# A change to a kernel

A Trainium2 kernel in raw Bass for eight cores. Each change is traced through the code before it is run; then its result is given, and at the end why.

## The inputs

From the reference program:

~~~python
D_MODEL = 1024
BATCH = 8
SEQ = 2048
DEPTH = 2
N_A_LAYERS = DEPTH // 2
N_B_LAYERS = DEPTH - N_A_LAYERS
HEAD_DIM = 64
RWKV_HEADS = D_MODEL // HEAD_DIM
DECAY_LORA = 64
AAA_LORA = 64
GATE_LORA = 160
ATTN_HEADS = D_MODEL // HEAD_DIM
KV_HEADS = 4
GROUP = ATTN_HEADS // KV_HEADS
WINDOW = 128
BLOCK = 128
D_FF = 2816
CONV_WIDTH = 3
RMS_EPS = 1e-6
GN_EPS = 64e-5
NEG_INF = -1e30
def setup_inputs(seed: int = 0) -> dict:
    key = jax.random.key(seed)
    ks = jax.random.split(key, 27)
    nrm = lambda k, shape, scale: jax.random.normal(k, shape, jnp.float32) * scale
    D, NA, NB = D_MODEL, N_A_LAYERS, N_B_LAYERS
    return {
        'x': nrm(ks[0], (BATCH, SEQ, D), 1.0),
        'norm_g': 1.0 + nrm(ks[1], (DEPTH, 4, D), 0.05),
        'mu': jax.random.uniform(ks[2], (NA, 6, D), jnp.float32),
        'w_rkv': nrm(ks[3], (NA, 3, D, D), D ** -0.5),
        'w_decay0': jax.random.uniform(ks[4], (NA, D), jnp.float32, -6.5, -1.5),
        'w_decay1': nrm(ks[5], (NA, D, DECAY_LORA), D ** -0.5),
        'w_decay2': nrm(ks[6], (NA, DECAY_LORA, D), 0.1 * DECAY_LORA ** -0.5),
        'a0': nrm(ks[7], (NA, D), 0.1),
        'a1': nrm(ks[8], (NA, D, AAA_LORA), D ** -0.5),
        'a2': nrm(ks[9], (NA, AAA_LORA, D), 0.5 * AAA_LORA ** -0.5),
        'g1': nrm(ks[10], (NA, D, GATE_LORA), D ** -0.5),
        'g2': nrm(ks[11], (NA, GATE_LORA, D), GATE_LORA ** -0.5),
        'k_k': 0.85 + nrm(ks[12], (NA, D), 0.05),
        'k_a': 1.0 + nrm(ks[13], (NA, D), 0.05),
        'r_k': nrm(ks[14], (NA, RWKV_HEADS, HEAD_DIM), 0.1),
        'gn_g': 1.0 + nrm(ks[15], (NA, D), 0.05),
        'gn_b': nrm(ks[16], (NA, D), 0.01),
        'w_o_rwkv': nrm(ks[17], (NA, D, D), D ** -0.5),
        'kv_g': 1.0 + nrm(ks[18], (D,), 0.05),
        'w_kv': nrm(ks[19], (D, 2 * KV_HEADS * HEAD_DIM), D ** -0.5),
        'w_q': nrm(ks[20], (NB, D, ATTN_HEADS * HEAD_DIM), D ** -0.5),
        'sinks': nrm(ks[21], (NB, ATTN_HEADS), 0.5),
        'w_o_attn': nrm(ks[22], (NB, ATTN_HEADS * HEAD_DIM, D), (ATTN_HEADS * HEAD_DIM) ** -0.5),
        'w_up': nrm(ks[23], (DEPTH, D, 2 * D_FF), D ** -0.5),
        'conv_w': nrm(ks[24], (DEPTH, CONV_WIDTH, 2 * D_FF), CONV_WIDTH ** -0.5),
        'conv_b': nrm(ks[25], (DEPTH, 2 * D_FF), 0.01),
        'w_down': nrm(ks[26], (DEPTH, D_FF, D), D_FF ** -0.5),
    }
~~~

## The kernel

This version passes the check below. Parts that the changes do not touch are left out, as marked.

~~~python
import numpy as np
import concourse.bass as bass
import concourse.mybir as mybir
from contextlib import ExitStack
from concourse.bass_utils import run_bass_kernel_spmd
F32 = mybir.dt.float32
BF16 = mybir.dt.bfloat16
AF = mybir.ActivationFunctionType
ALU = mybir.AluOpType
AX = mybir.AxisListType
T, D, DFF = 2048, 1024, 2816
NCST = 1352
# ... lines 13 to 856 left out
def tail(k):
# ... lines 858 to 943 left out
    def pe(e, w):
        def pre_stat(l, tg):
            w.wait_ge(a_fln, 4 * l + tg - 1)
            if l == 0 and tg == 2:
                w.wait_ge(a_zl, 4)
            if l == 1:
                w.wait_ge(a_pln, 3 if tg < 2 else 4)
                w.wait_ge(a_wo, 24 if tg < 2 else 32)
            for c in range(8):
                w.wait_ge(a_fsq, squared(l, tg) + c + 1)
                ins = e.matmul(k.bank(6 + tg % 2), k.onesb, sqs(l, tg, c), start=c == 0, stop=c == 7)
            ins.then_inc(p_fss, 1)
# ... lines 956 to 997 left out
        def down_stat(l, hf, oc, lo=0, hi=2):
# ... lines 999 to 1056 left out
                w.wait_ge(a_vv, min(2 * p + 6, 8))
                if p >= 2:
                    w.wait_ge(a_qq, 12)
                    w.wait_ge(a_pln, p)
            elif oc == 1:
                w.wait_ge(v_qq, min(5 * (p + 2) + 1, 20))
                w.wait_ge(a_wo, 8 * p)
            else:
                w.wait_ge(a_wo, 8 * p + oc - 1)
            for kk in range(8):
                ins = e.matmul(k.bank(6 + oc % 2), wo[:, kk, oc * 128:(oc + 1) * 128], oT[:, kk, :], start=kk == 0, stop=kk == 7)
            ins.then_inc(p_wo, 1)
        def post_stat(p):
            w.wait_ge(a_wo, 8 * p + 7)
            for c in range(8):
                w.wait_ge(g_osq, 8 * p + c + 1)
                ins = e.matmul(k.bank(6), k.onesb, sq[c], start=c == 0, stop=c == 7)
            ins.then_inc(p_post, 1)
        def scores(i):
            b, u, tg = i // 4, i % 4, i // 16
            w.wait_ge(a_P, i - 1)
            w.wait_ge(v_kk, 2 * tg + 2)
            w.wait_ge(a_qq, 3 * tg + 3)
            w.wait_ge(v_qq, 5 * tg + 5)
            w.wait_ge(g_ini, 1)
            w.wait_ge(v_ini, 3)
            banks = [S[i % 2][:, x * 512:(x + 1) * 512].rearrange("p (h s) -> p h s", h=2) for x in range(2)]
            for x in range(2):
                e.matmul(banks[x], k.identb, (amask0 if b == 0 else amask).unsqueeze(1).to_broadcast([128, 2, 256]), start=True, stop=False)
                e.matmul(banks[x][:, :, 0:1], k.onesb, skz[:, 4 * u + x:4 * u + x + 3:2].unsqueeze(2), start=False, stop=False)
            for j in range(2):
                for x in range(2):
                    sl = slice(x * 64, x * 64 + 64)
                    ins = e.matmul(banks[x][:, j, 1:256], qT[tg % 2][sl, 2 * u + j, (b % 4) * 128:(b % 4 + 1) * 128],
                                   kT[sl, u // 2, b * 128 + 1:(b + 2) * 128], start=False, stop=j == 1)
            ins.then_inc(p_sc, 1)
        def turn_p(i):
            w.wait_ge(a_P, i + 1)
            w.wait_ge(v_PT, i)
            for hh in range(4):
                for j in range(2):
                    ins = e.transpose(k.bankb(BPT, (hh * 2 + j) * 128, (hh * 2 + j + 1) * 128), Pb[i % 2][:, hh, j * 128:(j + 1) * 128], k.identb)
            ins.then_inc(p_PT, 1)
        def weighted(i):
            b, u = i // 4, i % 4
            w.wait_ge(v_PT, i + 1)
            w.wait_ge(v_o, i)
            w.wait_ge(a_oT, i // 4)
            w.wait_ge(a_vv, min(2 * (b // 4) + 2, 8))
            w.wait_ge(g_vz, 2 * (b // 4) + 2)
            for hh in range(4):
                x, j = hh // 2, hh % 2
                kv = (u // 2) * 2 + x
                out = k.bank(BO, (2 * j + x) * 65, (2 * j + x + 1) * 65)
                e.matmul(out, PT[i % 2][:, hh, 0, :], vz[:, (b - 1) % 10, kv, :], start=True, stop=False)
                ins = e.matmul(out, PT[i % 2][:, hh, 1, :], vt[:, b % 10, kv, :], start=False, stop=True)
            ins.then_inc(p_o, 1)
        def turn_o(b):
            w.wait_ge(v_o, 4 * b + 4)
            for c in range(8):
                ins = e.transpose(k.bankb(BO, c * 128, (c + 1) * 128), otok[b % 2][:, c * 128:(c + 1) * 128], k.identb)
            ins.then_inc(p_oT, 1)
        def z_out(q):
            tg, oc = q // 8, q % 8
            w.wait_ge(d_wo, 16)
            if q >= 4:
                w.wait_ge(v_zc if q % 2 == 0 else a_zc, q // 2 - 1)
            for kk in range(8):
                ins = e.matmul(k.bank(q % 4), wz[:, kk, oc * 128:(oc + 1) * 128], zT[:, kk, tg * 512:(tg + 1) * 512],
                               start=kk == 0, stop=kk == 7)
            ins.then_inc(p_zo, 1)
        def z_stat(q):
            tg, oc = q // 8, q % 8
            w.wait_ge(a_zl, tg - 1)
            if tg == 3:
                w.wait_ge(a_fln, 1)
            w.wait_ge(a_zq, q + 1)
            e.matmul(k.bank(zbank(tg)), k.onesb, zsq[q % 2], start=oc == 0, stop=oc == 7).then_inc(p_zs, 1)
        def layer(l):
            for hf in range(2):
                for n in range(44):
                    up(l, hf, n)
                    if l == 1 and hf == 0 and n == 0: post_stat(3)
                    if hf == 0 and n in (18, 26): pre_stat(l, 2 + (n - 18) // 8)
                    if hf == 1 and n == 0: down_stat(l, 0, 7)
                for oc in range(8):
                    down(l, hf, oc)
                    if 0 < oc < 7 or oc == 7 and hf == 0: down_stat(l, hf, oc - 1)
                    if l == 0 and hf == 1 and oc == 5: att_stat(0)
        for q in range(32):
            z_out(q)
            if q >= 3: z_stat(q - 3)
            if q == 23: pre_stat(0, 0)
        z_stat(29)
        z_stat(30)
        pre_stat(0, 1)
        z_stat(31)
        layer(0)
        att_keys(0, 0)
        down_stat(0, 1, 7, 1, 2)
        att_keys(0, 1)
        for j in range(2):
            att_values(0, j)
        for c in range(8):
            att_queries(0, c)
        att_stat(1)
        for s in range(NB + 3):
            t, l = s // 16, s % 16
            if s < NB: scores(s)
            if s % 4 == 2 and s >= 6: turn_o((s - 6) // 4)
            if 1 <= s <= NB: turn_p(s - 1)
            if 2 <= s <= NB + 1: weighted(s - 2)
            if t < 3:
                if l == (2 if t == 0 else 0):
                    att_keys(t + 1, 0)
                    att_keys(t + 1, 1)
                if l == (3 if t == 0 else 1):
                    att_values(t + 1, 0)
                    att_values(t + 1, 1)
                    att_queries(t + 1, 0)
            if 1 <= t <= 3 and 2 <= l <= 5:
                out_proj(t - 1, 2 * l - 4)
                out_proj(t - 1, 2 * l - 3)
            if 1 <= t <= 3 and l == 7: post_stat(t - 1)
            if t < 3 and 7 <= l <= 13: att_queries(t + 1, l - 6)
            if t < 2 and l == 14: att_stat(t + 2)
            if s == NB - 7: pre_stat(1, 0)
            if s == NB: pre_stat(1, 1)
        for oc in range(8):
            out_proj(3, oc)
        layer(1)
        down_stat(1, 1, 7, 1, 2)
    def act(e, w):
        def pre_square(l, tg, c):
            if l == 0:
                w.wait_ge(v_zx, 8 * tg + c + 1)
                if tg >= 2:
                    w.wait_ge(p_zo, 32)
            else:
                w.wait_ge(v_xx, 8 * tg + 8)
                w.wait_ge(p_vv, 8)
                w.wait_ge(p_qq, 32)
                if tg >= 2:
                    w.wait_ge(p_wo, 32)
            e.activation(sqs(l, tg, c), X(tg, c), AF.Square).then_inc(a_fsq, 1)
        def pre_rstd(l, tg):
            w.wait_ge(p_fss, 4 * l + tg + 1)
            if l == 0:
                w.wait_ge(g_zn, 32 if tg >= 2 else 0)
                w.wait_ge(v_fh, 8 * (tg - 1))
            else:
                w.wait_ge(v_hh, 32)
                w.wait_ge(v_fh, 32 + 8 * min(tg, 2))
            e.activation(rr(l, tg), k.bank(6 + tg % 2), AF.Ln, bias=k.eps_rms, scale=1.0 / D).then_inc(a_fln, 1)
            w.wait_ge(a_fln, 4 * l + tg + 1)
            e.activation(rr(l, tg), rr(l, tg), AF.Exp, scale=-0.5).then_inc(a_frs, 1)
        def bias(l, hf, n):
            H = 2 * l + hf
            N, ch = 44 * H + n, chan(n)
            w.wait_ge(g_G, 22 * H + n // 2 - 1)
            if l == 0 and hf == 0:
                w.wait_ge(v_zx, 16)
            w.wait_ge(p_up, N + 1)
            e.activation(cv[n % 4], pair(hf, n), AF.Identity, bias=cb(l, ch), scale=cw(l, 2, ch)).then_inc(a_cv, 1)
        def gelu(l, hf, n):
            H = 2 * l + hf
            w.wait_ge(v_cv, 44 * H + n + 1)
# ... lines 1224 to 1226 left out
            w.wait_ge(v_do, q + 1)
            w.wait_ge(p_ds, q - 3)
            e.activation(osq[q % 4], O(hf, oc, g), AF.Square).then_inc(a_dq, 1)
        def down_rstd(l, hf, g):
            H = 2 * l + hf
            w.wait_ge(p_ds, 16 * H + 15 + g)
            w.wait_ge(v_fh, 32 * l + 32)
            w.wait_ge(g_dm, 16 * H)
            e.activation(r[g], k.bank(6 + g), AF.Ln, bias=k.eps_rms, scale=1.0 / D).then_inc(a_dl, 1)
            w.wait_ge(a_dl, 2 * H + g + 1)
            e.activation(r[g], r[g], AF.Exp, scale=-0.5).then_inc(a_dr, 1)
        def att_norm(n):
            w.wait_ge(p_pre, n + 1)
            w.wait_ge(v_hh, 8 * n)
            w.wait_ge(a_stg, 24)
            e.activation(rs, k.bank(bk6(n)), AF.Ln, bias=k.eps_rms, scale=1.0 / D).then_inc(a_ln, 1)
            w.wait_ge(a_ln, n + 1)
            e.activation(rs, rs, AF.Exp, scale=-0.5).then_inc(a_rs, 1)
        def post_norm(p):
            w.wait_ge(p_post, p + 1)
            w.wait_ge(g_or, 8 * p)
            e.activation(pr, k.bank(6), AF.Ln, bias=k.eps_rms, scale=1.0 / D).then_inc(a_pln, 1)
            w.wait_ge(a_pln, p + 1)
            e.activation(pr, pr, AF.Exp, scale=-0.5).then_inc(a_pr, 1)
        def att_values(n, j):
            b = (4 * n + 2 * j) % 10
            w.wait_ge(p_vv, 2 * n + j + 1)
            w.wait_ge(p_o, 16 * n + 8 * j - 32)
            w.wait_ge(g_vz, 2 * n + j - 4)
            e.activation(vt[:, b:b + 2, :, 0:64], k.bank(bk6(n) + 1 - j).rearrange("p (b h f) -> p b h f", b=2, h=4), AF.Copy).then_inc(a_vv, 1)
        def att_queries(n, c):
            w.wait_ge(p_qq, 8 * n + c + 1)
            w.wait_ge(p_sc, 16 * n - 16)
            if n == 1 and c >= 4:
                w.wait_ge(g_dm, 32)
            e.activation(qT[n % 2][:, c, :], k.bank(bk6(n)), AF.Copy, scale=0.125).then_inc(a_qq, 1)
        def softmax(i):
            w.wait_ge(v_mx, i + 1)
            w.wait_ge(p_PT, i - 1)
            for hh in range(4):
                ins = e.activation(Pb[i % 2][:, hh, :], S[i % 2][:, hh * 256:(hh + 1) * 256], AF.Exp, bias=nm[i % 4][:, hh:hh + 1])
            ins.then_inc(a_P, 1)
        def out_copy(p, oc):
            w.wait_ge(p_wo, 8 * p + oc + 1)
            w.wait_ge(v_xx, 8 * p)
            w.wait_ge(v_dx, 32)
            e.activation(o[:, oc, :], k.bank(6 + oc % 2), AF.Copy).then_inc(a_wo, 1)
        def turn_o(b):
            w.wait_ge(p_oT, b + 1)
            w.wait_ge(p_wo, 8 * (b // 4))
            e.activation(oT[:, :, (b % 4) * 128:(b % 4 + 1) * 128], k.bankb(BO).rearrange("p (c t) -> p c t", c=8), AF.Copy).then_inc(a_oT, 1)
        def stage(i):
            w.wait_ge(d_stg[i % 2], 16 * (i // 2 + 1))
            if i < 16:
                w.wait_ge(v_dx, 16)
                out, gain = wq[:, i // 2, (i % 2) * 512:(i % 2 + 1) * 512], k.pcol(4, i // 2)
            else:
                w.wait_ge(g_G, 44)
                out, gain = wkv[:, i - 16, :], k.pcol(21, i - 16)
            e.activation(out, stg[i % 2], AF.Copy, scale=gain).then_inc(a_stg, 1)
        def z_copy(q):
            w.wait_ge(p_zo, q + 1)
            if q >= 24:
                w.wait_ge(v_zx, q - 23)
            e.activation(yo[q // 8][q % 8], k.bank(q % 4), AF.Copy).then_inc(a_zc, 1)
        def z_square(q):
            if q % 2 == 0:
                w.wait_ge(v_zc, q // 2 + 1)
            else:
                w.wait_ge(a_zc, q // 2 + 1)
            w.wait_ge(p_zs, q - 1)
            e.activation(zsq[q % 2], yo[q // 8][q % 8], AF.Square).then_inc(a_zq, 1)
        def z_rstd(tg):
            w.wait_ge(p_zs, 8 * tg + 8)
            w.wait_ge(g_zn, 8 * tg)
            e.activation(zr, k.bank(zbank(tg)), AF.Ln, bias=k.eps_rms, scale=1.0 / D).then_inc(a_zl, 1)
            w.wait_ge(a_zl, tg + 1)
            e.activation(zr, zr, AF.Exp, scale=-0.5).then_inc(a_zr, 1)
        def layer(l):
            for hf in range(2):
# ... lines 1307 to 1313 stand in the diff
                        down_rstd(l, 0, 0)
                        down_rstd(l, 0, 1)
                    if l == 0 and hf == 1 and 26 <= n < 42: stage(n - 26)
                    if n % 2 == 1: gelu(l, hf, n - 1)
                for oc in range(8):
                    if l == 0 and hf == 1 and oc < 4:
                        stage(16 + 2 * oc)
                        stage(17 + 2 * oc)
                    for g in range(2):
                        down_square(l, hf, oc, g)
                    if l == 0 and hf == 1 and oc == 5: att_norm(0)
            down_rstd(l, 1, 0)
            down_rstd(l, 1, 1)
        for q in range(32):
            if q % 2 == 1: z_copy(q)
            z_square(q)
            if q in (10, 18, 26): z_rstd(q // 8 - 1)
            if 13 <= q < 21: pre_square(0, 0, q - 13)
            if q == 25: pre_rstd(0, 0)
            if q >= 24: pre_square(0, 1, q - 24)
        pre_rstd(0, 1)
        layer(0)
        for j in range(2):
            att_values(0, j)
        for c in (2, 4, 6):
            att_queries(0, c)
        att_norm(1)
        for s in range(NB + 3):
            t, l = s // 16, s % 16
            if s % 4 == 2 and s >= 6: turn_o((s - 6) // 4)
            if s < NB: softmax(s)
            if 1 <= t <= 3 and 2 <= l <= 5:
                out_copy(t - 1, 2 * l - 4)
                out_copy(t - 1, 2 * l - 3)
            if t < 3:
                if l == (3 if t == 0 else 1):
                    att_values(t + 1, 0)
                    att_values(t + 1, 1)
                if l in (8, 10, 12): att_queries(t + 1, l - 6)
            if 1 <= t <= 3 and l == 7: post_norm(t - 1)
            if t < 2 and l == 14: att_norm(t + 2)
            if t == 3: pre_square(1, l // 8, l % 8)
            if s == NB - 6: pre_rstd(1, 0)
            if s == NB + 1: pre_rstd(1, 1)
        for oc in range(8):
            out_copy(3, oc)
        layer(1)
    def dve(e, w):
        def scaled(l, tg, c):
            w.wait_ge(a_frs, 4 * l + tg + 1)
            if l == 1:
                w.wait_ge(p_qq, 32)
                if tg >= 2:
                    w.wait_ge(p_wo, 32)
            elif tg >= 2:
                w.wait_ge(p_zo, 32)
            e.scalar_tensor_tensor(hF[tg // 2][:, c, (tg % 2) * 512:(tg % 2 + 1) * 512], X(tg, c), k.pcol(4 * l + 2, c), rr(l, tg),
                                   ALU.mult, ALU.mult).then_inc(v_fh, 1)
        def conv(l, hf, n):
            H = 2 * l + hf
            N, ch, C, ps = 44 * H + n, chan(n), cv[n % 4], pair(hf, n)
            w.wait_ge(a_cv, N + 1)
            e.scalar_tensor_tensor(C[:, 1:1024], ps[:, 0:1023], cw(l, 1, ch), C[:, 1:1024], ALU.mult, ALU.add).then_inc(v_c1, 1)
            w.wait_ge(v_c1, N + 1)
            e.scalar_tensor_tensor(C[:, 2:1024], ps[:, 0:1022], cw(l, 0, ch), C[:, 2:1024], ALU.mult, ALU.add)
            if hf == 0:
                e.tensor_copy(halo[:, ch, :], ps[:, 1022:1024]).then_inc(v_cv, 1)
            else:
                w.wait_ge(v_hc, 4 * l + 4)
                e.tensor_tensor(C[:, 0:2], C[:, 0:2], hc[:, ch, :], ALU.add).then_inc(v_cv, 1)
        def halo_parts(l):
            w.wait_ge(v_cv, 44 * 2 * l + 44)
            e.tensor_tensor(hc[:, :, 0], halo[:, :, 0], cwa(l, 0), ALU.mult).then_inc(v_hc, 1)
            e.tensor_tensor(hx, halo[:, :, 1], cwa(l, 1), ALU.mult).then_inc(v_hc, 1)
            e.tensor_tensor(hc[:, :, 1], halo[:, :, 1], cwa(l, 0), ALU.mult).then_inc(v_hc, 1)
            w.wait_ge(v_hc, 4 * l + 3)
            e.tensor_tensor(hc[:, :, 0], hc[:, :, 0], hx, ALU.add).then_inc(v_hc, 1)
        def down_copy(l, hf, oc, g):
            H = 2 * l + hf
            if hf == 1 and oc == 7 and g == 0:
                w.wait_ge(p_d7, l + 1)
            else:
                w.wait_ge(p_dn, 8 * H + oc + 1)
            e.tensor_copy(O(hf, oc, g), down_bank(hf, oc, g)).then_inc(v_do, 1)
        def update(l, hf, g, oc):
            x = X(2 * hf + g, oc)
            w.wait_ge(g_dm, 16 * (2 * l + hf) + (5 if l == 1 and hf == 1 else 8) * g + oc + 1)
            e.scalar_tensor_tensor(x, O(hf, oc, g), k.pcol(4 * l + 3, oc), x, ALU.mult, ALU.add).then_inc(v_dx, 1)
        def att_scaled(n, lo=0, hi=8):
            w.wait_ge(a_rs, n + 1)
            w.wait_ge(p_qq, 8 * n)
            for c in range(lo, hi):
                e.tensor_tensor(hA[:, c, :], X(n, c), rs, ALU.mult).then_inc(v_hh, 1)
        def att_keys(n, g):
            w.wait_ge(p_kk, 2 * n + g + 1)
            e.tensor_copy(kT[:, g, 128 + n * 512:128 + (n + 1) * 512], k.bank(bk6(n) + 1 - g)).then_inc(v_kk, 1)
        def att_queries(n, c):
            w.wait_ge(p_qq, 8 * n + c + 1)
            w.wait_ge(p_sc, 16 * n - 16)
            if n == 1 and c >= 4:
                w.wait_ge(g_dm, 32)
            e.tensor_scalar(qT[n % 2][:, c, :], k.bank(bk6(n) + 1), 0.125, None, ALU.mult).then_inc(v_qq, 1)
        def maximum(i):
            w.wait_ge(p_sc, i + 1)
            w.wait_ge(a_P, i - 3)
            e.tensor_reduce(nm[i % 4], S[i % 2].rearrange("p (h s) -> p h s", h=4), AX.X, ALU.max, negate=True).then_inc(v_mx, 1)
        def turn_p(i):
            w.wait_ge(p_PT, i + 1)
            w.wait_ge(p_o, i - 1)
            e.tensor_copy(PT[i % 2].rearrange("p h j q -> p (h j q)"), k.bankb(BPT)).then_inc(v_PT, 1)
        def weighted(i):
            b, u = i // 4, i % 4
            O = k.bank(BO, 0, 260).rearrange("p (j x f) -> p j x f", j=2, x=2)
            w.wait_ge(p_o, i + 1)
            w.wait_ge(v_o, i - 3)
            e.reciprocal(rd[i % 4].rearrange("p (j x) -> p j x", j=2), O[:, :, :, 64]).then_inc(v_rd, 1)
            w.wait_ge(v_rd, i + 1)
            w.wait_ge(p_oT, b - 1)
            e.tensor_tensor(otok[b % 2][:, u * 256:(u + 1) * 256].rearrange("p (j x f) -> p j x f", j=2, x=2),
                            O[:, :, :, 0:64],
                            rd[i % 4].rearrange("p (j x) -> p j x", j=2).unsqueeze(3).to_broadcast([128, 2, 2, 64]),
                            ALU.mult).then_inc(v_o, 1)
        def att_update(p, oc):
            w.wait_ge(g_or, 8 * p + oc + 1)
            e.scalar_tensor_tensor(X(p, oc), o[:, oc, :], k.pcol(5, oc), X(p, oc), ALU.mult, ALU.add).then_inc(v_xx, 1)
        def z_copy(q):
            w.wait_ge(p_zo, q + 1)
            if q >= 24:
                w.wait_ge(v_zx, q - 23)
            e.tensor_copy(yo[q // 8][q % 8], k.bank(q % 4)).then_inc(v_zc, 1)
        def z_update(tg, oc):
            w.wait_ge(d_x[tg], 32)
            w.wait_ge(g_zn, 8 * tg + oc + 1)
            e.scalar_tensor_tensor(X(tg, oc), yo[tg][oc], k.pcol(1, oc), X(tg, oc), ALU.mult, ALU.add).then_inc(v_zx, 1)
        def last(g, oc):
            w.wait_ge(a_dr, 6 + g + 1)
            e.scalar_tensor_tensor(O(1, oc, g), O(1, oc, g), k.pcol(7, oc), r[g], ALU.mult, ALU.mult).then_inc(v_lo, 1)
            w.wait_ge(v_lo, 3 * g + oc - 4)
            e.tensor_tensor(X(2 + g, oc), X(2 + g, oc), O(1, oc, g), ALU.add).then_inc(v_ly, 1)
        def layer(l):
# ... lines 1454 to 1460 stand in the diff
                    if hf == 1 and 8 <= n < 24: update(l, 0, (n - 8) // 8, (n - 8) % 8)
                if hf == 0: halo_parts(l)
                for oc in range(8):
                    for g in range(2):
                        w.wait_ge(v_dx, 16 * (2 * l + hf))
                        down_copy(l, hf, oc, g)
                    if l == 0 and hf == 1 and oc == 5: att_scaled(0)
        for q in range(32):
            if q % 2 == 0: z_copy(q)
            if 12 <= q < 20: z_update(0, q - 12)
            if 22 <= q < 30: z_update(1, q - 22)
            if q >= 26: scaled(0, 0, q - 26)
        for c in range(6, 8):
            scaled(0, 0, c)
        for c in range(8):
            scaled(0, 1, c)
        z_update(2, 0)
        layer(0)
        e.tensor_copy(skb, sinks)
        e.memset(skz, 0.0).then_inc(v_ini, 1)
        w.wait_ge(v_ini, 1)
        e.tensor_tensor(skf, sinks, skb, ALU.subtract)
        e.tensor_copy(skz[0:1, :], skb[0:1, :]).then_inc(v_ini, 1)
        w.wait_ge(v_ini, 2)
        e.tensor_copy(skz[32:33, :], skf[32:33, :]).then_inc(v_ini, 1)
        for g in range(2):
            att_keys(0, g)
        for i, c in enumerate((0, 1, 3, 5, 7)):
            att_queries(0, c)
            if i > 0:
                update(0, 1, 0, 2 * i - 2)
                update(0, 1, 0, 2 * i - 1)
        for s in range(NB + 3):
            t, l = s // 16, s % 16
            if s < NB: maximum(s)
            if 1 <= s <= NB: turn_p(s - 1)
            if 2 <= s <= NB + 1: weighted(s - 2)
            if s < 2: att_scaled(1, 4 * s, 4 * s + 4)
            if 2 <= s < 10: update(0, 1, 1, s - 2)
            if t < 3:
                if l == (2 if t == 0 else 0):
                    att_keys(t + 1, 0)
                    att_keys(t + 1, 1)
                if l == (3 if t == 0 else 1): att_queries(t + 1, 0)
                if l in (7, 9, 11, 13): att_queries(t + 1, l - 6)
            if 1 <= t <= 3 and 8 <= l <= 15: att_update(t - 1, l - 8)
            if t < 2 and l == 15: att_scaled(t + 2)
            if t == 3 and 11 <= l <= 14:
                scaled(1, 0, 2 * l - 22)
                scaled(1, 0, 2 * l - 21)
        for c in range(8):
            scaled(1, 1, c)
        layer(1)
        for g in range(2):
            last(g, 5)
            update(1, 1, g, 0)
            last(g, 6)
            for oc in range(1, 3):
                update(1, 1, g, oc)
            last(g, 7)
            for oc in range(3, 5):
                update(1, 1, g, oc)
        w.wait_ge(v_dx, 58)
        w.wait_ge(v_ly, 6)
    def pool(e, w):
        def up_load(l, hf, n):
            H = 2 * l + hf
            if n >= 42:
                w.wait_ge(p_up, 44 * H + n - 2)
            elif n >= 6:
                w.wait_ge(p_up, 44 * H + n - 5)
            elif hf == 1:
                w.wait_ge(p_dn, 8 * H if n >= 3 else 8 * H - 1)
            elif l == 0:
                w.wait_ge(v_zx, 17 if n == 5 else 0)
            else:
                if n < 4:
                    w.wait_ge(p_sc, 48)
                else:
                    w.wait_ge(p_post, 4)
            e.dma_start(out=wup[slot(n)], in_=d["w_up"][l, chan(n), :, :, :]).then_inc(d_wup[slot(n)], 16)
        def down_load(l, hf, oc):
            H = 2 * l + hf
            if oc == 0:
                w.wait_ge(p_up, 44 * H + 39)
            elif oc == 1:
                w.wait_ge(p_up, 44 * H + 44)
            else:
                w.wait_ge(p_dn, 8 * H + oc - 1)
            e.dma_start(out=wdn[oc % 2], in_=d["w_down"][l, oc, :, :, :]).then_inc(d_wdn[oc % 2], 16)
        def gated(l, hf, i):
            H = 2 * l + hf
            w.wait_ge(a_ge, 22 * H + i + 1)
            w.wait_ge(v_cv, 44 * H + 2 * i + 2)
            w.wait_ge(p_dn, 8 * H)
            if l == 0 and hf == 0:
                w.wait_ge(p_zo, 32)
                w.wait_ge(v_zx, 24 if i >= 16 else 0)
            if l == 1 and hf == 0:
                w.wait_ge(p_wo, 32)
                if i >= 19:
                    w.wait_ge(p_post, 4)
                    w.wait_ge(g_or, 32)
            b = 2 * (i % 2)
            e.tensor_tensor(G[:, i, :], cv[b], cv[b + 1], ALU.mult).then_inc(g_G, 1)
        def normed(l, hf, g, oc):
            w.wait_ge(a_dr, 2 * (2 * l + hf) + g + 1)
            e.tensor_tensor(O(hf, oc, g), O(hf, oc, g), r[g], ALU.mult).then_inc(g_dm, 1)
        def att_squares(n):
            w.wait_ge(p_pre, n)
            w.wait_ge(p_post, n - 2)
            w.wait_ge(v_dx, 8 * n + 8)
            if n == 0:
                w.wait_ge(g_G, 44)
            else:
                w.wait_ge(p_dn, 16)
                w.wait_ge(a_stg, 24)
            for c in range(8):
                e.tensor_tensor(hA[:, c, :] if n == 0 else sq[c], X(n, c), X(n, c), ALU.mult).then_inc(g_sq, 1)
        def att_values(n, j):
            b = (4 * n + 2 * j) % 10
            w.wait_ge(a_vv, 2 * n + j + 1)
            w.wait_ge(p_o, 16 * n + 8 * j - 28)
            e.tensor_scalar(vz[:, b:b + 2, :, 0:64], vt[:, b:b + 2, :, 0:64], no_first, None, ALU.mult).then_inc(g_vz, 1)
        def out_square(p, oc):
            w.wait_ge(a_wo, 8 * p + oc + 1)
            w.wait_ge(p_pre, min(p + 3, 4))
            w.wait_ge(p_post, p)
            e.tensor_tensor(sq[oc], o[:, oc, :], o[:, oc, :], ALU.mult).then_inc(g_osq, 1)
        def out_norm(p, oc):
            w.wait_ge(a_pr, p + 1)
            w.wait_ge(g_osq, 8 * p + 8)
            e.tensor_tensor(o[:, oc, :], o[:, oc, :], pr, ALU.mult).then_inc(g_or, 1)
        def z_norm(tg, oc):
            w.wait_ge(a_zr, tg + 1)
            e.tensor_tensor(yo[tg][oc], yo[tg][oc], zr, ALU.mult).then_inc(g_zn, 1)
        def layer(l):
# ... lines 1598 to 1605 stand in the diff
                    if n == 40: down_load(l, hf, 0)
                    if n == 43: down_load(l, hf, 1)
                    if n % 2 == 1: gated(l, hf, n // 2)
                    if hf == 1 and 4 <= n < 20: normed(l, 0, (n - 4) // 8, (n - 4) % 8)
                for oc in range(2, 8):
                    down_load(l, hf, oc)
                    if l == 0 and hf == 1 and oc == 5: att_squares(0)
                if hf == 0:
                    for n in range(5):
                        up_load(l, 1, n)
        for n in range(5):
            up_load(0, 0, n)
        for tg in range(2):
            for oc in range(8):
                z_norm(tg, oc)
        w.wait_ge(v_fh, 16)
        z_norm(2, 0)
        layer(0)
        w.wait_ge(p_dn, 16)
        e.memset(kT[:, :, 0:128], 0.0)
        e.memset(vz[:, 9, :, 0:64], 0.0)
        e.memset(vt[:, :, :, 64:65], 1.0)
        e.memset(vz[:, :, :, 64:65], 1.0).then_inc(g_ini, 1)
        att_squares(1)
        for oc in range(8):
            normed(0, 1, 0, oc)
        for j in range(2):
            att_values(0, j)
        for oc in range(8):
            normed(0, 1, 1, oc)
        for s in range(NB + 3):
            t, l = s // 16, s % 16
            if s == 8:
                w.wait_ge(v_dx, 24)
                e.dma_start(out=wo, in_=d["w_o_attn"][:, :, :]).then_inc(d_woa, 16)
            if t < 3 and l == (3 if t == 0 else 1):
                att_values(t + 1, 0)
                att_values(t + 1, 1)
            if 1 <= t <= 3 and 2 <= l <= 5:
                out_square(t - 1, 2 * l - 4)
                out_square(t - 1, 2 * l - 3)
            if 1 <= t <= 3 and l == 8:
                for oc in range(8):
                    out_norm(t - 1, oc)
            if t < 2 and l == 9: att_squares(t + 2)
            if t == 3 and l == 1:
                for n in range(4):
                    up_load(1, 0, n)
        for oc in range(8):
            out_square(3, oc)
        up_load(1, 0, 4)
        layer(1)
        for g in range(2):
            for oc in range(5):
                normed(1, 1, g, oc)
        w.wait_ge(g_dm, 58)
    def sp(e, w):
        load_x(k, e, w, d_x, lambda tg: None)
        w.wait_ge(v_zx, 24)
        for i in range(24):
            w.wait_ge(a_stg, i - 1)
            src = d["w_q"][:, i // 2, (i % 2) * 512:(i % 2 + 1) * 512] if i < 16 else d["w_kv"][:, i - 16, :]
            e.dma_start(out=stg[i % 2], in_=src).then_inc(d_stg[i % 2], 16)
        for hf in range(2):
            for g in range(2):
                tg = 2 * hf + g
                for oc in ((0, 1, 2, 3, 4, 5, 6, 7) if hf == 0 else (5, 0, 6, 1, 2, 7, 3, 4)):
                    if hf == 1 and oc >= 5:
                        w.wait_ge(v_ly, 3 * g + oc - 4)
                    else:
                        w.wait_ge(v_dx, 32 + 16 * hf + (5 if hf else 8) * g + oc + 1)
                    e.dma_start(out=d["y"][oc * 128:(oc + 1) * 128, tg * 512:(tg + 1) * 512], in_=X(tg, oc)).then_inc(d_y, 16)
        w.wait_ge(d_y, 16 * 32)
    k.run(pe=pe, act=act, dve=dve, pool=pool, sp=sp)
def build():
    nc = bass.Bass("TRN2", target_bir_lowering=False)
    dram = {}
    def din(name, shape):
        dram[name] = nc.dram_tensor(name, list(shape), F32, kind="ExternalInput").ap()
    din("x", [4, 128, 8, 512]); din("cst", [128, NCST]); din("par", [128, NPAR]);
# ... lines 1686 to 1694 left out
        before = list(k.sems)
# ... lines 1696 to 1773 left out
~~~

## The check

Each version is built for the chip and then run in the instruction-level simulator with its race detector on. The run must end, and the outputs must be finite and agree with the reference within bounds. A version can fail by a data race, a semaphore race, a deadlock, NaN or inf, wrong values, a read of memory that it has not written, or a refusal by the build. The simulator fills memory that was never written with NaN and refuses most reads of bytes that still belong to an earlier tile. The race detector takes semaphore waits and drains, with what follows from them, as order. Queue order serves between TensorE's matmuls and transposes, except in the row-tile case below; on another engine it does not order a compute instruction's write after an earlier compute instruction's read, whatever the distance. It also counts as data races, when nothing orders them, two engines on one PSUM bank and 32-partition quadrant, reads included; two matmuls from different row tiles of one tiling mode into one bank and quadrant; and two Pool instructions in which different Q7 cores both read or both write the same 16 partitions, the cores being counted from each operand's start partition. A wait on an engine's compute instruction covers its earlier compute instructions. Most reads of SBUF or PSUM bytes last written under another tensor's name are refused, padding included.

## Change 1, to the kernel above

~~~diff
--- before.py
+++ after.py
@@ -1307,7 +1307,7 @@
                 for n in range(44):
                     bias(l, hf, n)
                     if l == 1 and hf == 0 and n == 0: post_norm(3)
-                    if l == 0 and hf == 0 and n == 7: z_rstd(3)
+                    if l == 0 and hf == 0 and n == 11: z_rstd(3)
                     if hf == 0 and 10 <= n < 26: pre_square(l, 2 + (n - 10) // 8, (n - 10) % 8)
                     if hf == 0 and n in (19, 27): pre_rstd(l, 2 + (n - 19) // 8)
                     if hf == 1 and n == 0:
@@ -1454,7 +1454,9 @@
             for hf in range(2):
                 for n in range(44):
                     conv(l, hf, n)
-                    if l == 0 and hf == 0 and 1 <= n < 16: z_update(2 + n // 8, n % 8)
+                    if l == 0 and hf == 0 and 1 <= n < 24 and n % 3 > 0:
+                        i = 2 * (n // 3) + n % 3
+                        if i < 16: z_update(2 + i // 8, i % 8)
                     if l == 1 and hf == 0 and 2 <= n < 10: att_update(3, n - 2)
                     if hf == 0 and 21 <= n < 29: scaled(l, 2, n - 21)
                     if hf == 0 and 29 <= n < 37: scaled(l, 3, n - 29)
@@ -1598,8 +1600,9 @@
             for hf in range(2):
                 for n in range(44):
                     if n + 5 < 44: up_load(l, hf, n + 5)
-                    if l == 0 and hf == 0 and n < 7: z_norm(2, n + 1)
-                    if l == 0 and hf == 0 and 7 <= n < 15: z_norm(3, n - 7)
+                    if l == 0 and hf == 0 and n < 23 and n % 3 < 2:
+                        i = 2 * (n // 3) + n % 3 + 1
+                        if i < 16: z_norm(2 + i // 8, i % 8)
                     if l == 1 and hf == 0 and n < 2:
                         for oc in range(4):
                             out_norm(3, 4 * n + oc)
~~~

### Trace

1. Hunks in order.
- ACT `layer`: `z_rstd(3)` goes from n == 7 to n == 11 of layer 0, half 0. It touches `zr`, `k.bank(zbank(3))`, `a_zl`, `a_zr`, and waits on `p_zs` and `g_zn`.
- DVE `layer`: the 15 `z_update` calls spread from n = 1..15 to two in every three n. They touch `X`, `yo[2]`, `yo[3]`, `v_zx`.
- Pool `layer`: the 15 `z_norm` calls spread from n = 0..14 over a longer range. They touch `yo`, `zr`, `g_zn`.

2. Index coverage, Pool: `i = 2 * (n // 3) + n % 3 + 1` with n % 3 < 2. n = 0, 1, 3, 4, 6, 7, 9 give i = 1..7, tile group 2. n = 10, 12, 13, 15, 16, 18, 19, 21 give i = 8..15, tile group 3. n = 22 gives 16 and is skipped. With `z_norm(2, 0)` before the layer, every (tg, oc) is normed once and in order. `g_zn` becomes 17 + i after index i: 24 at n = 9, 25 at n = 10, 30 at n = 18, 31 at n = 19, 32 at n = 21.

3. Index coverage, DVE: n = 1, 2, 4, 5, 7, 8, 10 give 1..7; n = 11, 13, 14, 16, 17, 19, 20, 22 give 8..15; n = 23 gives 16 and is skipped. `v_zx` reaches 24 at n = 10, 25 at n = 11 and 32 at n = 22. Each update waits `g_zn` at 8 * tg + oc + 1, matching step 2.

4. Can `z_rstd(3)` at ACT n = 11 run? It needs `p_zs` 32, from `z_stat(31)` before PE's layer, and `g_zn` 24, from Pool n = 9. Pool reaches n = 9 after `gated(3)` at n = 7, which needs `a_ge` 4 from gelu(6) at ACT n = 7. `bias` at n = 11 needs `g_G` 4, also that `gated(3)`. Pool n = 10 then takes `a_zr` 4. No cycle here; overwriting `zr` is protected by `w.wait_ge(g_zn, 8 * tg)`.

5. Is the statistics bank overwritten before the later read? `pre_stat(0, 2)` at PE n = 18 uses bank 6 and has `w.wait_ge(a_zl, 4)`, so it follows `z_rstd(3)`. The definition of `zbank` is left out.

6. Do the ACT squares still get their data? `pre_square(0, 2, c)` at n = 10 + c waits `v_zx` 17 + c: at n = 10 that is the pre-layer update, at n = 17 it is 24 from DVE n = 10. For tile group 3, n = 18 needs 25 (DVE n = 11) and n = 19 needs 26 (DVE n = 13). These are all behind ACT's place, so they can be met.

7. The other reader of the moved count is `pre_rstd(0, 2)`, at ACT n = 19: `w.wait_ge(g_zn, 32 if tg >= 2 else 0)`. It now needs `z_norm(3, 7)`, Pool n = 21. Can Pool reach n = 21 with ACT stopped at n = 19? In Pool's n = 19, after `z_norm(3, 6)` makes `g_zn` 31, comes `gated(l, hf, n // 2)`, that is i = 9, with `w.wait_ge(a_ge, 22 * H + i + 1)`, so `a_ge` 10.

8. Who makes `a_ge` 10? `if n % 2 == 1: gelu(l, hf, n - 1)` on ACT issues gelu(0) at n = 1 up to gelu(16) at n = 17, nine in all. The tenth, gelu(18), is at n = 19. In the printed body it stands after `if hf == 0 and n in (19, 27): pre_rstd(...)`. The increment itself lies in left-out lines, but one per gelu is what `gated`'s wait counts.

9. So ACT at n = 19 waits for `g_zn` 32 before issuing gelu(18); Pool holds at `gated(9)` for gelu(18) with `g_zn` at 31. The Trainium skill states that the ScalarE and GpSimd queues are strict FIFO, so neither passes its wait. In the old order, `z_norm(3, 7)` came at Pool n = 14, ahead of `gated(7)`, so the count was 32 well before this place.

10. Could something stop earlier? `up_load` at Pool n needs up(n - 1) finished, and gated(8) at n = 17 needs gelu(16), issued at ACT n = 17. `scaled` first comes at DVE n = 21. No earlier stop or unordered access appears in the printed lines.

11. The coverage, the `zr` reuse and the bank guard hold. The cycle between `pre_rstd(0, 2)` and `gated(9)` holds on every schedule, so the forecast is a deadlock in layer 0, half 0.

Verdict before the run: it deadlocks (chance of passing: 2 in 100).

### Result

The version deadlocked.

~~~text
DeadlockException: Deadlock detected!
simulate(): machine quiescent with 5 timeline(s) still parked — deadlock:
  Core 0: ACT waits for PL, PL waits for ACT.
  Core 0: ACT is stuck at I-33475 (EventSemaphore, just before kernel.py:1210): g_zn (Sem112) is 31 and must be >= 32. PL I-37168 (TensorTensor, kernel.py:1598) would add 1, but comes 7 instructions after I-37161, where PL is stuck.
  Core 0: PL is stuck at I-37161 (EventSemaphore, just before kernel.py:1567): a_ge (Sem132) is 9 and must be >= 10. ACT I-33481 (Activation, kernel.py:1224) would add 1, but comes 6 instructions after I-33475, where ACT is stuck; 78 more instructions would add to it.
  Core 0: DVE is stuck at I-35148 (EventSemaphore, just before kernel.py:1376): a_cv (Sem128) is 20 and must be >= 21. ACT I-33484 (Activation, kernel.py:1220) would add 1, but comes 9 instructions after I-33475, where ACT is stuck; 155 more instructions would add to it.
  Core 0: PE is stuck at I-25868 (EventSemaphore, just before kernel.py:973): v_cv (Sem131) is 20 and must be >= 21. DVE I-35152 (TensorCopy, kernel.py:1380) would add 1, but comes 4 instructions after I-35148, where DVE is stuck; 155 more instructions would add to it.
  Core 0: SP is stuck at I-38003 (EventSemaphore, just before kernel.py:1671): a_stg (Sem148) is 0 and must be >= 1. ACT I-33732 (Activation, kernel.py:1286) would add 1, but comes 257 instructions after I-33475, where ACT is stuck; 23 more instructions would add to it.
~~~

## Trying a fix

Steps 7 to 9 found it: ACT waits in `pre_rstd(0, 2)` for `g_zn` 32 and has 31, and PL waits in `gated(9)` for `a_ge` 10 and has 9. A repair can issue gelu(18) before that `g_zn` wait; exchanging the two on ACT does so and keeps the spread.

~~~diff
--- before.py
+++ after.py
@@ -1310,5 +1310,4 @@
                     if l == 0 and hf == 0 and n == 11: z_rstd(3)
                     if hf == 0 and 10 <= n < 26: pre_square(l, 2 + (n - 10) // 8, (n - 10) % 8)
-                    if hf == 0 and n in (19, 27): pre_rstd(l, 2 + (n - 19) // 8)
                     if hf == 1 and n == 0:
                         down_rstd(l, 0, 0)
@@ -1316,4 +1315,5 @@
                     if l == 0 and hf == 1 and 26 <= n < 42: stage(n - 26)
                     if n % 2 == 1: gelu(l, hf, n - 1)
+                    if hf == 0 and n in (19, 27): pre_rstd(l, 2 + (n - 19) // 8)
                 for oc in range(8):
                     if l == 0 and hf == 1 and oc < 4:
~~~

`gelu(18)` needs `v_cv` 19, which DVE reaches before `scaled` at n = 21. `gated(9)` then runs, and Pool's loads at n = 20 and 21 need only `p_up` 20 and 21, so `z_norm(3, 7)` can make `g_zn` 32. At n = 27 the exchange needs `v_cv` 27, also within reach. The risk is an overlap in left-out tile placements, now that `yo[3]` and `zr` are used longer; the printed waits show none. Chance of passing: 87 in 100.

The patched version passed the check.

The pass confirms that issuing gelu(18) first removes the deadlock, a cure that keeps the whole spread; the patched version was not run on a chip. It gives up starting `pre_rstd` ahead of the gelu at n = 19 and 27, in both layers. The exchange at n = 27 and in layer 1 was not needed for this fault and was not tested alone. Issuing `z_norm(3, 7)` ahead of Pool's `gated(9)` would be another place to mend.

## Why change 1 failed

The call that brings a count to the value waited for must not sit on its queue behind work that needs what the waiting engine issues after its wait. This follows from the code and from the strict FIFO that the Trainium skill gives for ScalarE and GpSimd. Before the change, Pool's last norm came at n = 14, ahead of `gated` 7.

A chip would likely hang too (not run), since the skill names an unsatisfiable set of waits as a cause of hangs.

The trace in hindsight. Steps 7 to 9 decided it, and they hold. Step 8 rested on left-out lines for one `a_ge` increment per gelu; the message settles that, with 9 reached, one from the named instruction and 78 more, 88 in all, which is 22 for each of four halves. Step 5 left `zbank` open; the pass of the patched version shows no fault there but does not print the definition. Step 10's claim of no earlier stop is borne out by the counts at the park, and its claim of no unordered access agrees with the pass, which keeps the spread calls.

To carry over. When calls that raise a count are spread over later iterations of one engine's loop, find every wait on a count that they raise, and check that nothing on their queue ahead of the call that reaches that count needs, directly or through other engines, work that the waiting engine issues after that wait.
